# Triangular-inverse levels of the RWKV pair step: the transposed factor is taken from the inverse itself by identity matmuls, and the evacuation of the inverse is shared between the scalar and vector engines

A Trainium2 kernel in raw Bass, reviewed for correctness before it was run.

## The reference

~~~python
import jax, jax.numpy as jnp
from jax import lax
import numpy as np
D_MODEL = 1024
BATCH = 1
SEQ = 512
DEPTH = 1
CHUNK = 64
RWKV_HEADS = 16
RWKV_HEAD_DIM = 64
RWKV_DIM = RWKV_HEADS * RWKV_HEAD_DIM
DECAY_LORA = 64
ICL_LORA = 64
GATE_LORA = 128
RWKV_COLS = 3 * RWKV_DIM + DECAY_LORA + ICL_LORA + GATE_LORA
RWKV_SPLITS = (RWKV_DIM, 2 * RWKV_DIM, 3 * RWKV_DIM, 3 * RWKV_DIM + DECAY_LORA, 3 * RWKV_DIM + DECAY_LORA + ICL_LORA)
GN_EPS = 64e-5
ATT_HQ = 16
ATT_HKV = 4
ATT_GROUP = ATT_HQ // ATT_HKV
ATT_DH = 64
WINDOW = 128
WINDOW_CHUNKS = WINDOW // CHUNK
Q_COLS = ATT_HQ * ATT_DH
KV_COLS = ATT_HKV * ATT_DH
QKV_COLS = Q_COLS + 2 * KV_COLS
N_BRANCH = 2
GATE_COLS = N_BRANCH * D_MODEL
IN_COLS = RWKV_COLS + QKV_COLS + GATE_COLS
D_FF = 2816
CONV_WIDTH = 3
RMS_EPS = 1e-6
NEG_INF = -1e30
kernel_name = 'hybrid_rwkv7_swa_sink_convffn'
def rmsnorm(x, g):
    xf = x.astype(jnp.float32)
    y = xf * lax.rsqrt(jnp.mean(xf * xf, axis=-1, keepdims=True) + RMS_EPS)
    return (y * g.astype(jnp.float32)).astype(x.dtype)
def token_shift(z):
    return jnp.pad(z[:, :-1], ((0, 0), (1, 0), (0, 0)))
def rwkv7_time_mix(z, mu, w0, w2, a0, a2, g2, k_k, k_a, r_k, lnx_w, lnx_b):
    B, T, _ = z.shape
    f32 = jnp.float32
    z = z + (token_shift(z) - z) * mu
    r, k, v, zw, za, zg = jnp.split(z, RWKV_SPLITS, axis=-1)
    w_log = -jax.nn.softplus(-(w0 + jnp.tanh(zw) @ w2).astype(f32)) - 0.5
    decay = jnp.exp(-jnp.exp(w_log))
    a = jax.nn.sigmoid((a0 + za @ a2).astype(f32))
    g = jax.nn.sigmoid(zg) @ g2
    def heads(t):
        return t.reshape(B, T, RWKV_HEADS, RWKV_HEAD_DIM)
    kf = k.astype(f32)
    kk = heads(kf * k_k.astype(f32))
    kk = kk / jnp.maximum(jnp.sqrt(jnp.sum(kk * kk, axis=-1, keepdims=True)), 1e-12)
    k_mod = kf * (1.0 + (a - 1.0) * k_a.astype(f32))
    rh, wh, kh, vh, ah = heads(r.astype(f32)), heads(decay), heads(k_mod), heads(v.astype(f32)), heads(a)
    def tm(t):
        return jnp.swapaxes(t, 0, 1)
    def step(S, inp):
        r_t, w_t, k_t, v_t, aa_t, bb_t = inp
        sa = jnp.einsum('bhvk,bhk->bhv', S, aa_t)
        S = S * w_t[:, :, None, :] + sa[..., None] * bb_t[:, :, None, :] + v_t[..., None] * k_t[:, :, None, :]
        y_t = jnp.einsum('bhvk,bhk->bhv', S, r_t)
        return S, y_t
    S0 = jnp.zeros((B, RWKV_HEADS, RWKV_HEAD_DIM, RWKV_HEAD_DIM), f32)
    _, y = lax.scan(step, S0, (tm(rh), tm(wh), tm(kh), tm(vh), tm(-kk), tm(kk * ah)))
    y = tm(y)
    mean = jnp.mean(y, axis=-1, keepdims=True)
    var = jnp.mean(jnp.square(y - mean), axis=-1, keepdims=True)
    y = (y - mean) * lax.rsqrt(var + GN_EPS)
    y = y.reshape(B, T, RWKV_DIM) * lnx_w.astype(f32) + lnx_b.astype(f32)
    bonus = jnp.sum(rh * kh * r_k.astype(f32), axis=-1, keepdims=True) * vh
    y = (y + bonus.reshape(B, T, RWKV_DIM)) * g.astype(f32)
    return y.astype(z.dtype)
def window_sink_attention(q, k, v, sink):
    B, T, _ = q.shape
    f32 = jnp.float32
    n_chunks = T // CHUNK
    qb = q.reshape(B, n_chunks, CHUNK, ATT_HKV, ATT_GROUP, ATT_DH).astype(f32)
    kb = k.reshape(B, n_chunks, CHUNK, ATT_HKV, ATT_DH).astype(f32)
    vb = v.reshape(B, n_chunks, CHUNK, ATT_HKV, ATT_DH).astype(f32)
    pad = ((0, 0), (WINDOW_CHUNKS - 1, 0), (0, 0), (0, 0), (0, 0))
    kp = jnp.pad(kb, pad)
    vp = jnp.pad(vb, pad)
    keys = jnp.concatenate([kp[:, i:i + n_chunks] for i in range(WINDOW_CHUNKS)], axis=2)
    vals = jnp.concatenate([vp[:, i:i + n_chunks] for i in range(WINDOW_CHUNKS)], axis=2)
    key_chunk = (jnp.arange(n_chunks)[:, None] - (WINDOW_CHUNKS - 1)
                 + jnp.repeat(jnp.arange(WINDOW_CHUNKS), CHUNK)[None, :])
    valid = key_chunk >= 0
    s = jnp.einsum('bcqhgd,bckhd->bchgqk', qb, keys) * (ATT_DH ** -0.5)
    s = jnp.where(valid[None, :, None, None, None, :], s, NEG_INF)
    sink_logit = jnp.broadcast_to(sink.astype(f32).reshape(ATT_HKV, ATT_GROUP)[None, None, :, :, None, None],
                                  s.shape[:-1] + (1,))
    p = jax.nn.softmax(jnp.concatenate([s, sink_logit], axis=-1), axis=-1)[..., :-1]
    o = jnp.einsum('bchgqk,bckhd->bcqhgd', p, vals)
    return o.reshape(B, T, Q_COLS).astype(q.dtype)
def conv_ffn(h, w_up, conv_w, conv_b, w_down):
    T = h.shape[1]
    u = h @ w_up
    up = jnp.pad(u, ((0, 0), (CONV_WIDTH - 1, 0), (0, 0)))
    c = conv_b + sum(conv_w[i] * up[:, i:i + T] for i in range(CONV_WIDTH))
    gate, val = jnp.split(c, 2, axis=-1)
    return (jax.nn.silu(gate) * val) @ w_down
def setup_inputs(seed: int = 0) -> dict:
    key = jax.random.key(seed)
    ks = jax.random.split(key, 32)
    f32 = jnp.float32
    L = DEPTH
    def nrm(k, shape, scale):
        return jax.random.normal(k, shape, f32) * scale
    return {
        'x': nrm(ks[0], (BATCH, SEQ, D_MODEL), 1.0),
        'norm1_g': 1.0 + nrm(ks[1], (L, D_MODEL), 0.05),
        'w_in': nrm(ks[2], (L, D_MODEL, IN_COLS), D_MODEL ** -0.5),
        'rwkv_mu': jax.random.uniform(ks[3], (L, RWKV_COLS), f32),
        'w0': jax.random.uniform(ks[4], (L, RWKV_DIM), f32, -6.0, 0.0),
        'w2': nrm(ks[5], (L, DECAY_LORA, RWKV_DIM), 0.1),
        'a0': nrm(ks[6], (L, RWKV_DIM), 0.5),
        'a2': nrm(ks[7], (L, ICL_LORA, RWKV_DIM), ICL_LORA ** -0.5),
        'g2': nrm(ks[8], (L, GATE_LORA, RWKV_DIM), GATE_LORA ** -0.5),
        'k_k': 0.85 + nrm(ks[9], (L, RWKV_DIM), 0.05),
        'k_a': 1.0 + nrm(ks[10], (L, RWKV_DIM), 0.05),
        'r_k': nrm(ks[11], (L, RWKV_HEADS, RWKV_HEAD_DIM), 0.1),
        'lnx_w': 1.0 + nrm(ks[12], (L, RWKV_DIM), 0.05),
        'lnx_b': nrm(ks[13], (L, RWKV_DIM), 0.02),
        'b_qkv': nrm(ks[14], (L, QKV_COLS), 0.02),
        'attn_sink': nrm(ks[15], (L, ATT_HQ), 1.0),
        'gate_b': nrm(ks[16], (L, GATE_COLS), 0.1),
        'w_proj_a': nrm(ks[17], (L, RWKV_DIM, D_MODEL), RWKV_DIM ** -0.5),
        'w_proj_b': nrm(ks[18], (L, Q_COLS, D_MODEL), Q_COLS ** -0.5),
        'w_out': nrm(ks[19], (L, D_MODEL, D_MODEL), D_MODEL ** -0.5),
        'norm2_g': 1.0 + nrm(ks[20], (L, D_MODEL), 0.05),
        'w_up': nrm(ks[21], (L, D_MODEL, 2 * D_FF), D_MODEL ** -0.5),
        'conv_w': nrm(ks[22], (L, CONV_WIDTH, 2 * D_FF), CONV_WIDTH ** -0.5),
        'conv_b': nrm(ks[23], (L, 2 * D_FF), 0.02),
        'w_down': nrm(ks[24], (L, D_FF, D_MODEL), D_FF ** -0.5),
        'normf_g': 1.0 + nrm(ks[25], (D_MODEL,), 0.05),
    }
def reference(x, norm1_g, w_in, rwkv_mu, w0, w2, a0, a2, g2, k_k, k_a, r_k, lnx_w, lnx_b,
              b_qkv, attn_sink, gate_b, w_proj_a, w_proj_b, w_out, norm2_g, w_up, conv_w,
              conv_b, w_down, normf_g):
    for l in range(DEPTH):
        h = rmsnorm(x, norm1_g[l])
        z = h @ w_in[l]
        z_rwkv, z_qkv, z_gate = jnp.split(z, (RWKV_COLS, RWKV_COLS + QKV_COLS), axis=-1)
        z_qkv = z_qkv + b_qkv[l]
        q, k, v = jnp.split(z_qkv, (Q_COLS, Q_COLS + KV_COLS), axis=-1)
        gates = jax.nn.sigmoid(z_gate + gate_b[l])
        g_a, g_b = jnp.split(gates, N_BRANCH, axis=-1)
        y_a = rwkv7_time_mix(z_rwkv, rwkv_mu[l], w0[l], w2[l], a0[l], a2[l], g2[l],
                             k_k[l], k_a[l], r_k[l], lnx_w[l], lnx_b[l]) @ w_proj_a[l]
        y_b = window_sink_attention(q, k, v, attn_sink[l]) @ w_proj_b[l]
        x = x + (g_a * y_a + g_b * y_b) @ w_out[l]
        x = x + conv_ffn(rmsnorm(x, norm2_g[l]), w_up[l], conv_w[l], conv_b[l], w_down[l])
    return rmsnorm(x, normf_g)
_drawn_inputs = setup_inputs
def setup_inputs(seed=0):
    import zlib
    import numpy as np
    out = dict(_drawn_inputs(seed))
    spreads = {}
    factors = {'w2': 4.484,
     'k_k': 4.216,
     'k_a': 3.26,
     'lnx_w': 3.757,
     'lnx_b': 8.0,
     'b_qkv': 4.393,
     'attn_sink': 8.0,
     'gate_b': 4.425,
     'conv_b': 4.033}
    for name, (base, spread) in spreads.items():
        noise = np.random.default_rng([zlib.crc32(name.encode()), seed]).standard_normal(out[name].shape)
        drawn = base * np.exp(spread * noise) if base else spread * noise
        out[name] = __import__('jax').numpy.asarray(drawn.astype(out[name].dtype))
    for name, factor in factors.items():
        out[name] = (out[name] * factor).astype(out[name].dtype)
    return out
~~~

## The kernel before

This version passed the check below.

Parts that the change does not touch are left out, as marked.

~~~python
from contextlib import ExitStack, contextmanager
import numpy as np
import concourse.bass as bass
from concourse import mybir
F32 = mybir.dt.float32
F32R = mybir.dt.float32r
F16 = mybir.dt.float16
U32 = mybir.dt.uint32
ALU = mybir.AluOpType
ACT = mybir.ActivationFunctionType
AX = mybir.AxisListType.X
P = 128
T = 512
D = 1024
KT = D // P
NT = T // P
C = 128
HD = 64
PAIRS = 8
DFF = 2816
FT = DFF // P
RW = 3328
QKV = 1536
AC = 64
LEVELS = 7
CHAINED = 14
HALF_EXP = float(-0.5 * np.exp(-0.5))
NEG = -1e30
RAW, HL = 4, 2
N_AUX, N_QKV, N_RKV, N_GATE, N_PROJ, N_OUT, N_UP = 0, 2, 14, 38, 54, 70, 78
N_DOWN = N_UP + 2 * FT
N_END = N_DOWN + 3 * KT
DOWN_K = (8, 8, FT - 16)
PARAMS, N_PAR = {}, 0
# ... lines 35 to 39 left out
PAR_ROWS = (126, 88, 88)
# ... lines 41 to 55 left out
def build(nc, x, norm1_g, w_in, rwkv_mu, w0, w2, a0, a2, g2, k_k, k_a, r_k, lnx_w, lnx_b,
          b_qkv, attn_sink, gate_b, w_proj_a, w_proj_b, w_out, norm2_g, w_up, conv_w,
          conv_b, w_down, normf_g, out):
    with ExitStack() as ctx:
        def sb(name, shape, dt=F32):
            return ctx.enter_context(nc.sbuf_tensor(name, shape, dt))
        def sem(name):
            return ctx.enter_context(nc.semaphore(name))
# ... lines 64 to 94 left out
        K = 1024
# ... lines 96 to 108 left out
        XHL, ZR, QR, KVR = 0, 32 * K, 80 * K, 96 * K
        WR = KVR + 2 * 2 * (T + AC) * 4
# ... lines 111 to 195 left out
        gates = nc.dram_tensor("gates_scratch", (16, P, T), F32, kind="Internal").ap()
        ps = [ctx.enter_context(nc.psum_tensor(f"ps{b}", [P, T], F32)) for b in range(8)]
# ... lines 198 to 236 left out
        lora_ps = sem("lora_ps")
        sq_ready = sem("sq_ready")
        ss_ps = sem("ss_ps")
        norm_ready = sem("norm_ready")
        kex_ready = sem("kex_ready")
        kn_ps = sem("kn_ps")
        kqn_ready = sem("kqn_ready")
        tanh_ready = sem("tanh_ready")
        rel_ready = sem("rel_ready")
        exps_ready = sem("exps_ready")
        ops_ready = sem("ops_ready")
        hats_ready = sem("hats_ready")
        kmod_ready = sem("kmod_ready")
        removed_ready = sem("removed_ready")
        end_ready = sem("end_ready")
        rk_product = sem("rk_product")
        rk_ready = sem("rk_ready")
        g_ps = sem("g_ps")
        g_ready = sem("g_ready")
        tok_ps = sem("tok_ps")
        tok_ready = sem("tok_ready")
        vp_ready = sem("vp_ready")
        n1_ready = sem("n1_ready")
        n2_ready = sem("n2_ready")
        v_ps = sem("v_ps")
        v_ready = sem("v_ready")
        y_ps = sem("y_ps")
        y_ready = sem("y_ready")
        x_ps = sem("x_ps")
        x_ready = sem("x_ready")
        r_ps = sem("r_ps")
        r_ready = sem("r_ready")
        n_ps = sem("n_ps")
        xf_ready = sem("xf_ready")
        z_ps = sem("z_ps")
        z_ready = sem("z_ready")
        u_ps = sem("u_ps")
        u_ready = sem("u_ready")
        s_ps = sem("s_ps")
        s_ready = sem("s_ready")
        out_ps = sem("out_ps")
        y_copied = sem("y_copied")
        mean_ps = sem("mean_ps")
        yc_ready = sem("yc_ready")
        ysq_ready = sem("ysq_ready")
        var_ps = sem("var_ps")
        std_ready = sem("std_ready")
        vex_ready = sem("vex_ready")
        rstd_ps = sem("rstd_ps")
        bonus_ps = sem("bonus_ps")
        gmul_ps = sem("gmul_ps")
        yh_ready = sem("yh_ready")
        yl_ready = sem("yl_ready")
        mix_ready = sem("mix_ready")
        mh_ready = sem("mh_ready")
# ... lines 292 to 325 left out
        def flat(ap):
            return ap.rearrange("p a b -> p (a b)")
        def load_values(n, b):
            return (n - b) * 8 + 32
        block = ctx.enter_context(nc.Block())
        @block.sync
        def _(sp):
# ... lines 333 to 337 left out
            def by_k(b, src, kn=KT):
                h = kn // 2
                return [(raw[:, b, 0:h, :], src[:, 0:h]), (raw[:, b, h:kn, :], src[:, h:kn])]
            def by_col(b, lo, hi):
                return [(raw[:, b, :, 0:HD], lo), (raw[:, b, :, HD:P], hi)]
            for j in range(NT):
                sp.dma_start(xt[:, j, :], x_v[:, j, :]).then_inc(x_in[j], 16)
            for n in range(2):
                load(n, n, by_k(n, w_in_v[:, :, 3 * D + n * P:3 * D + (n + 1) * P]), reuse=False)
            o = PARAMS["bq"][0]
            bq, bk = b_qkv[0][0:D], b_qkv[0][D:QKV]
# ... lines 349 to 555 left out
        def _(act):
            chain = Chain(act, act_chain)
            def split(n, b, hb, first=False):
                act.wait_ge(loaded[b], load_values(n, b))
                if not first:
                    act.wait_ge(slot_done, n - 1)
                act.activation(flat(whi[:, hb]), flat(raw[:, b]), ACT.Copy).then_inc(w_hi, 1)
            def table(func):
                act.activation(spare[:, :], eps_col[:, 0:1], func)
# ... lines 565 to 578 left out
            act.wait_ge(par_t, 1)
            act.activation(par[:, :], ps[7][:, 0:N_PAR], ACT.Copy).then_inc(par_ready, 1)
            act.wait_ge(par_ready, 1)
            split(0, 0, 0, first=True)
# ... lines 583 to 587 left out
            def keep(dst, n, bank, mt):
                act.wait_ge(slot_done, n + 1)
                act.activation(dst, ps[bank][:, :], ACT.Copy, scale=omu[:, mt:mt + 1] if
                               isinstance(mt, int) else omu[:, bass.ds(mt, 1)]).then_inc(half_read, 1)
            act.wait_ge(consts, 2)
            act.wait_ge(par_ready, 2)
# ... lines 594 to 626 left out
            def values_back(c):
                act.wait_ge(vtok_ps, c + 1)
                act.activation(vtok[:, :, 0:4:3, :],
                               ps[4][:, 0:2 * P].rearrange("p (g h v) -> p g h v", g=2, h=2),
                               ACT.Copy).then_inc(vtok_ready, 1)
            def exponentials(c):
                act.wait_ge(sc_ready, c + 1)
# ... lines 634 to 656 left out
            def attend(i, c, w, follow=2):
# ... lines 658 to 665 left out
                for g in range(2):
                    act.activation(flat(pt[:, 4 * g:4 * g + 4, :]), ps[5 + g][:, :], ACT.Copy)\
                        .then_inc(pt_ready, 1)
                if follow > 0:
# ... lines 670 to 686 left out
            def key_square(n):
                act.activation(vfix[:, :], z[:, bass.ds(n + 16, 1), :], ACT.Copy)
                act.activation(t2[:, :], z[:, bass.ds(n + 8, 1), :], ACT.Square,
                               scale=pcol("kk", n)).then_inc(sq_ready, 1)
# ... lines 691 to 693 left out
            def key_norm_back(n):
                act.wait_ge(kn_ps, n + 1)
                act.activation(kqn[:, :], ps[6][:, :], ACT.Copy).then_inc(kqn_ready, 1)
            def decay_tanh(n):
                act.wait_ge(lora_ps, n * 2 + 1)
# ... lines 699 to 704 left out
            def exponentials_of(n, par2):
# ... lines 706 to 708 left out
                act.activation(e[:, :, 0:1], cum[:, :, C // 2 - 1:C // 2], ACT.Exp, scale=-1.0)
                act.activation(em[:, par2, :].unsqueeze(2), cum[:, :, C // 2 - 1:C // 2], ACT.Exp)
                act.activation(dtot[:, par2, :].unsqueeze(2), cum[:, :, C - 1:C], ACT.Exp)
                act.activation(ei[:, :], t0[:, :], ACT.Exp, scale=-1.0).then_inc(exps_ready, 1)
                table(ACT.Sqrt)
            def norm_head(d):
                act.wait_ge(out_ps, d + 1)
                act.activation(ysb[:, :], ps[6][:, :], ACT.Copy).then_inc(y_copied, 1)
            def norm_square(d):
                act.wait_ge(yc_ready, d + 1)
                act.activation(ysq[:, :], ysb[:, :], ACT.Square).then_inc(ysq_ready, 1)
            def deviation(d):
                act.wait_ge(var_ps, d + 1)
                act.activation(ystd[:, :], ps[4][:, 0:2 * NT], ACT.Sqrt, bias=eps_col[:, 1:2])\
                    .then_inc(std_ready, 1)
            def copies(n, d):
                if d is not None:
                    norm_head(d)
                act.wait_ge(g_ready, n * 8 + 4)
                act.activation(n1[:, :, :, :], gb[:, :, :, 0:C], ACT.Copy).then_inc(n1_ready, 1)
                if d is not None:
                    norm_square(d)
                act.wait_ge(tok_ps, n + 1)
                act.activation(flat(btok), ps[0][:, :], ACT.Copy).then_inc(tok_ready, 1)
                act.activation(flat(ktok), ps[1][:, :], ACT.Copy).then_inc(tok_ready, 1)
            def group(t, g):
                return t[:, 2 * g:2 * g + 2].rearrange("p j h t -> p (j h t)")
            def invert(n, par2, d, following=True):
                for lv in range(LEVELS):
                    for g in range(2):
                        act.wait_ge(x_ps, n * (2 * LEVELS) + (2 * lv + g + 1))
                        act.activation(group(xx, g), ps[2 * g + 1][:, :], ACT.Copy)\
                            .then_inc(x_ready, 1)
                    if lv == 0 and d is not None:
                        deviation(d)
                    if lv == 3 and following:
                        key_norm(n + 1)
                        table(ACT.Tanh)
                    if lv == 2:
                        act.wait_ge(rk_product, n + 1)
                        act.activation(z[:, bass.ds(n + 8, 1), :], z[:, bass.ds(n + 8, 1), :],
                                       ACT.Copy, scale=pcol("rk", n)).then_inc(rk_ready, 1)
                    if lv == 5 and following:
                        decay_tanh(n + 1)
                    if lv == 6 and following:
                        key_norm_back(n + 1)
                for g in range(2):
                    act.wait_ge(r_ps, n * 2 + g + 1)
                    act.activation(v1[:, 2 * g:2 * g + 2].rearrange("p j h t -> p (j h t)"),
                                   ps[2 * g][:, :], ACT.Copy).then_inc(r_ready, 1)
                if following:
                    rate_tanh(n + 1)
                    exponentials_of(n + 1, 1 - par2)
            def pcol(name, n):
                return par[:, bass.ds(n + PARAMS[name][0], 1)]
            def step(n, par2, following=True):
                copies(n, n - 1)
                if following:
                    key_square(n + 1)
                invert(n, par2, n - 1, following)
            key_square(0)
            key_norm(0)
            table(ACT.Tanh)
            decay_tanh(0)
            rate_tanh(0)
            key_norm_back(0)
            exponentials_of(0, 0)
            copies(0, None)
            key_square(1)
            invert(0, 0, None)
            with act.Fori(0, 3) as i:
                step(i * 2 + 1, 1)
                step(i * 2 + 2, 0)
            step(PAIRS - 1, 1, following=False)
            def hi_part(dst, src, i):
                act.activation(flat(dst[:, 2 * i:2 * i + 2]), flat(src[:, 2 * i:2 * i + 2]),
                               ACT.Copy).then_inc(yh_ready, 1)
            act.wait_ge(pair_done, 4)
            for i in range(2):
# ... lines 788 to 796 left out
            with act.Fori(0, 4) as i:
                for u in range(4):
# ... lines 799 to 804 left out
                    if u % 2:
                        act.wait_ge(mix_ready, m + 1)
                        act.activation(mh[:, bass.ds(m, 1), :], ta[:, u // 2, :], ACT.Copy)\
                            .then_inc(mh_ready, 1)
            with act.Fori(0, 2) as i:
                for u in range(4):
# ... lines 811 to 815 left out
                    act.activation(sq1[:, 0, :], ps[u % 2][:, :], ACT.Square)\
                        .then_inc(sq1_ready, 1)
                    act.activation(x1[:, bass.ds(m, 1), :], ps[u % 2][:, :], ACT.Copy)\
                        .then_inc(ps_free, 1)
                split(i * 4 + N_OUT + 5, 3, 1)
# ... lines 821 to 824 left out
            for k in range(KT):
                act.wait_ge(xs_ready, k + 1)
                act.activation(xnh[:, k, :], sq1[:, k % 2, :], ACT.Copy,
                               scale=col["gn2"][:, k:k + 1]).then_inc(xnh_ready, 1)
            with act.Fori(0, FT // 2) as i:
                for u in range(4):
# ... lines 831 to 838 left out
                    if u % 2 == 0:
                        act.wait_ge(ps_free, n + 1)
                        act.activation(cg[:, :], cg[:, :], ACT.Silu).then_inc(silu_ready, 1)
                    else:
                        act.wait_ge(h_ready, j + 1)
                        act.activation(hh[:, bass.ds(j, 1), :], cv[:, :], ACT.Copy)\
# ... lines 845 to 869 left out
        def _(dve):
# ... lines 871 to 895 left out
            def shift(dst, n, bank, mt):
                dve.wait_ge(half_read, n + 1 if isinstance(n, int) and n < 2 else n - (N_RKV - 2) + 1)
                dve.scalar_tensor_tensor(dst[:, 1:T], ps[bank][:, 0:T - 1],
                                         par[:, bass.ds(mt + om, 1)], dst[:, 1:T], ALU.mult,
                                         ALU.add).then_inc(ps_free, 1)
            split(2, 2, 0)
            shift(mixed[:, 0, :], 0, 0, 24)
# ... lines 903 to 940 left out
            with dve.Fori(1, 6) as i:
                for u in range(4):
                    rkv(i, u)
            def attend(i, c, w, last=False):
                if not last:
                    maxima(c + 1)
# ... lines 947 to 973 left out
            def prepare(n, par2):
# ... lines 975 to 979 left out
                def rates():
                    dve.wait_ge(tanh_ready, n * 2 + 2)
                    chain(dve.tensor_scalar(t1[:, :], t1[:, :], 0.5, 0.5, ALU.mult, ALU.add))
                def factor():
                    chain(dve.tensor_scalar(t2[:, :], t1[:, :], 1.0, pcol("ka", n), ALU.subtract,
                                            ALU.mult))
                def modified():
                    dve.scalar_tensor_tensor(kmod[:, :], t2[:, :], 1.0, k_p, ALU.add, ALU.mult)\
                        .then_inc(kmod_ready, 1)
                def removed():
                    chain(dve.tensor_tensor(t1[:, :], kkn[:, :], t1[:, :], ALU.mult))
                def a_tilde():
                    dve.wait_ge(exps_ready, n + 1)
                    if isinstance(n, int) and n == 0:
                        dve.wait_ge(consts, 3)
                        for u in range(2):
# ... lines 996 to 999 left out
                def r_tilde():
                    dve.tensor_tensor(ar[:, par2, :, C:2 * C], chunks(r_p), e[:, :, 1:C + 1],
                                      ALU.mult)
                def padded(dst, src, h, last=False):
                    def piece():
                        hs = slice(h * HD, (h + 1) * HD)
                        ins = dve.tensor_tensor(dst[hs, h, :], src[hs, :], ei[hs, :], ALU.mult)
                        if last:
                            ins.then_inc(ops_ready, 1)
                    return piece
                return [key, rates, factor, modified, removed, a_tilde, r_tilde,
                        padded(bp, t1, 0), padded(bp, t1, 1), padded(kp, kmod, 0),
                        padded(kp, kmod, 1, last=True)]
# ... lines 1013 to 1017 left out
            def spread(dst, src):
                return dve.tensor_copy(dst[:, :].rearrange("p (u v) -> p u v", v=HD),
                                       src[:, :].unsqueeze(2).to_broadcast([P, 2 * NT, HD]))
            def key_norms(n):
                dve.wait_ge(norm_ready, n + 1)
# ... lines 1023 to 1029 left out
            def masked(n, f):
                dst = (gb, gk)[f // 4][:, f % 4]
                dve.wait_ge(g_ps, n * 8 + f + 1)
                dve.memset(carrier[:, f:f + 1], 0.0)
                dve.copy_predicated(dst, causal[:, :].bitcast(U32).unsqueeze(1)
                                    .to_broadcast([P, 2, 2 * C]),
                                    ps[f % 4][:, :].rearrange("p (h t) -> p h t", h=2))\
                    .then_inc(g_ready, 1)
            def centre(d):
                dve.wait_ge(mean_ps, d + 1)
                dve.tensor_tensor(ysb[:, :], ysb[:, :], ps[4][:, :], ALU.subtract)\
                    .then_inc(yc_ready, 1)
            def add_bonus(d):
                dve.wait_ge(bonus_ps, d + 1)
                chain(dve.tensor_tensor(tile(d + 8), tile(d + 16), ps[5][:, :], ALU.mult))
            def scaled_output(d):
                dve.wait_ge(rstd_ps, d + 1)
                chain(dve.scalar_tensor_tensor(ysb[:, :], ysb[:, :], pcol("lw", d), ps[4][:, :],
                                               ALU.mult, ALU.mult))
            def with_bonus(d):
                chain(dve.scalar_tensor_tensor(ysb[:, :], ysb[:, :], pcol("lb", d), tile(d + 8),
                                               ALU.add, ALU.add))
            def gated(d):
                dve.wait_ge(gmul_ps, d + 1)
                dve.tensor_tensor(tile(d), ysb[:, :], ps[7][:, :], ALU.mult).then_inc(pair_done, 1)
            def invert(n, d, following=True):
                for lv in range(LEVELS):
                    for g in range(2):
                        dve.wait_ge(v_ps, n * (2 * LEVELS) + (2 * lv + g + 1))
                        mask = level_mask[:, lv, :].unsqueeze(1).to_broadcast([P, 4, C])
                        dve.tensor_tensor(v1[:, 2 * g:2 * g + 2].rearrange("p j h t -> p (j h) t"),
                                          ps[2 * g][:, :].rearrange("p (u t) -> p u t", t=C),
                                          mask, ALU.mult).then_inc(v_ready, 1)
                    for g in range(2):
                        yg = yy[:, 2 * g:2 * g + 2].rearrange("p j h t -> p (j h) t")
                        dve.wait_ge(y_ps, n * (2 * LEVELS) + (2 * lv + g + 1))
                        dve.tensor_tensor(yg, ps[2 * g][:, :].rearrange("p (u t) -> p u t", t=C),
                                          yg if lv else
                                          ident16[:, :].unsqueeze(1).to_broadcast([P, 4, C]),
                                          ALU.add).then_inc(y_ready, 1)
                    if lv == 1 and d is not None:
                        deviations(d)
                    if lv == 4 and following:
                        key_norms(n + 1)
                    if lv >= 2 and lv < 6 and d is not None:
                        (add_bonus, scaled_output, with_bonus, gated)[lv - 2](d)
                if following:
                    decays(n + 1)
                for g in range(2):
                    dve.wait_ge(n_ps, n * 2 + g + 1)
                    dve.tensor_tensor(xf[:, 2 * g:2 * g + 2].rearrange("p j h t -> p (j h t)"),
                                      ps[2 * g][:, :],
                                      xx[:, 2 * g:2 * g + 2].rearrange("p j h t -> p (j h t)"),
                                      ALU.add).then_inc(xf_ready, 1)
            def scan(d, par2, pieces):
                pieces = list(pieces)
                def fill():
                    if pieces:
                        pieces.pop(0)()
                dve.memset(state[:, :], 0.0)
                dve.memset(stm[:, :], 0.0).then_inc(s_ready, 1)
                for j in range(NT):
                    dve.wait_ge(z_ps, d * NT + j + 1)
                    dve.tensor_copy(zp[:, 0:4:3, :],
                                    ps[4 + j % 2][:, 0:P].rearrange("p (h v) -> p h v", h=2))\
                        .then_inc(z_ready, 1)
                    fill()
# ... lines 1097 to 1101 left out
                    if j < NT - 1:
                        dve.wait_ge(s_ps, d * (NT - 1) + j + 1)
                        chain(dve.scalar_tensor_tensor(state[:, :], state[:, :],
                                                       dtot[:, par2, j:j + 1],
                                                       ps[4 + j % 2][:, 0:P], ALU.mult, ALU.add))
                        dve.scalar_tensor_tensor(stm[:, :], state[:, :], em[:, par2, j + 1:j + 2],
                                                 headones[:, :], ALU.mult, ALU.mult)\
# ... lines 1109 to 1129 left out
            with chain.loop(3, 2 * CHAINED) as i:
                step(i * 2 + 1, 1)
                step(i * 2 + 2, 0)
            step(PAIRS - 1, 1, following=False)
            def y_lo(t, i):
                dst, src, hi = ((yal, z, yah), (ybl, q, ybh))[t]
# ... lines 1136 to 1149 left out
            with dve.Fori(0, 4) as i:
                for u in range(4):
# ... lines 1152 to 1158 left out
                    else:
# ... lines 1160 to 1162 left out
                        dve.tensor_tensor(ta[:, u // 2, :], ta[:, u // 2, :], gs[:, u // 2, 1, :],
                                          ALU.add).then_inc(mix_ready, 1)
                        dve.wait_ge(mh_ready, m + 1)
                        lo_part(ml[:, bass.ds(m, 1), :], ta[:, u // 2, :].unsqueeze(1),
# ... lines 1167 to 1197 left out
            with chain.loop(FT // 2, 4) as i:
                for u in range(4):
# ... lines 1200 to 1207 left out
                    dve.scalar_tensor_tensor(
                        c[:, 2:T], ps[u % 2][:, 0:T - 2],
                        par[:, bass.ds(j + (PARAMS["cw0"][0] + half), 1)], c[:, 2:T],
                        ALU.mult, ALU.add).then_inc(ps_free, 1)
                    if u % 2:
                        dve.wait_ge(ps_free, n + 1)
# ... lines 1214 to 1245 left out
            dve.wait_ge(y_sq, KT)
            dve.tensor_reduce(stat[:, 0:4], ysums[:, :, :], AX, ALU.add).then_inc(ysum_ready, 1)
            dve.wait_ge(y_rms, 1)
            dve.reciprocal(stat[:, 8:12], stat[:, 4:8]).then_inc(ysum_ready, 1)
# ... lines 1250 to 1255 left out
        def _(pe):
# ... lines 1257 to 1289 left out
            for n in range(2):
                product(n, n % 2, n % 2, xs(xh), xs(xl),
                        ready=(lambda k: pe.wait_ge(xl_ready, k + 1)) if n == 0 else None)
            def tiles(i, n0):
                for u in range(4):
# ... lines 1295 to 1316 left out
            with pe.Fori(1, 6) as i:
                tiles(i, N_RKV)
            def attend(i, c, w, last=False):
                n = i * 4 + N_GATE + 2 * w
                pe.wait_ge(probs_ready, c + 1)
# ... lines 1322 to 1346 left out
            pe.wait_ge(o_done, 8)
            L2 = 2 * LEVELS
            def decay_lora(n):
                pe.wait_ge(lora_copied, n + 1)
# ... lines 1351 to 1355 left out
            def by_token(bank, src, heads):
                for j in range(NT):
                    ins = pe.matmul(ps[bank][:, 2 * j:2 * j + 2], src[:, j * C:(j + 1) * C],
                                    heads[:, 0:P:HD], start=True, stop=True)
                return ins
            def turned(bank, src):
                for j in range(NT):
                    ins = pe.transpose(ps[bank][:, j * P:(j + 1) * P], src[:, j * P:(j + 1) * P],
                                       ident[:, :])
                return ins
            def key_sums(n):
                pe.wait_ge(sq_ready, n + 1)
# ... lines 1368 to 1386 left out
                    .then_inc(gmul_ps, 1)
            def norm_var(d):
                pe.wait_ge(ysq_ready, d + 1)
                by_token(4, ysq, headmean).then_inc(var_ps, 1)
            def scores(n, par2, d):
                pe.wait_ge(ops_ready, n + 1)
                for f in range(8):
                    src, j = (bp, kp)[f // 4], f % 4
                    if f == 4 and d is not None:
                        norm_mean(d)
                    if f >= 4:
                        pe.wait_ge(g_ready, n * 8 + f - 3)
                    for h in range(2):
                        ins = pe.matmul(ps[f % 4][:, h * 2 * C:(h + 1) * 2 * C],
                                        src[:, h, j * C:(j + 1) * C], ar[:, par2, j, :],
                                        start=True, stop=True)
                    ins.then_inc(g_ps, 1)
                if d is not None:
                    norm_var(d)
                pe.wait_ge(hats_ready, n + 1)
                pe.wait_ge(g_ready, n * 8 + 8)
                for b, src in ((0, t2), (1, t0), (2, vfix)):
                    ins = turned(b, src)
                ins.then_inc(tok_ps, 1)
                if d is not None:
                    bonus(d)
            def invert(n, d, following=True):
                pe.wait_ge(n1_ready, n + 1)
                for lv in range(LEVELS):
                    if lv == 1 and d is not None:
                        gate(d)
                    if lv == 2 and d is not None:
                        deviations(d)
                    if lv == 3 and following:
                        key_sums(n + 1)
                    if lv == 5 and following:
                        decay_lora(n + 1)
                    if lv == 6 and following:
                        key_norms(n + 1)
                    for g in range(2):
                        if lv == 0:
                            if g == 0:
                                pe.wait_ge(tok_ready, n * 2 + 1)
                            else:
                                pe.wait_ge(vp_ready, n + 1)
                        else:
                            pe.wait_ge(y_ready, n * L2 + (2 * (lv - 1) + g + 1))
                        for u in range(4):
                            j, h = 2 * g + u // 2, u % 2
                            ins = pe.matmul(ps[2 * g][:, u * C:(u + 1) * C], n1[:, j, h, :],
                                            yy[:, j, h, :] if lv else ident16[:, :],
                                            start=True, stop=True)
                        ins.then_inc(v_ps, 1)
                    for g in range(2):
                        pe.wait_ge(v_ready, n * L2 + (2 * lv + g + 1))
                        if lv:
                            pe.wait_ge(x_ready, n * L2 + (2 * (lv - 1) + g + 1))
                        elif g == 0:
                            pe.wait_ge(tok_ready, n * 2 + 2)
                        for u in range(4):
                            j, h = 2 * g + u // 2, u % 2
                            ins = pe.matmul(ps[2 * g][:, u * C:(u + 1) * C],
                                            xx[:, j, h, :] if lv else ident16[:, :],
                                            v1[:, j, h, :], start=True, stop=True)
                        ins.then_inc(y_ps, 1)
                        for u in range(4):
                            j, h = 2 * g + u // 2, u % 2
                            x_u = xx[:, j, h, :] if lv else ident16[:, :]
                            o = ps[2 * g + 1][:, u * C:(u + 1) * C]
                            pe.matmul(o, ident16[:, :], x_u, start=True, stop=False)
                            ins = pe.matmul(o, v1[:, j, h, :], x_u, start=False, stop=True)
                        ins.then_inc(x_ps, 1)
                if following:
                    if d is not None:
                        pe.wait_ge(pair_done, n)
                    rate_lora(n + 1)
                pe.wait_ge(n2_ready, n + 1)
                for g in range(2):
                    pe.wait_ge(y_ready, n * L2 + (2 * (LEVELS - 1) + g + 1))
                    pe.wait_ge(x_ready, n * L2 + (2 * (LEVELS - 1) + g + 1))
                    for u in range(4):
                        j, h = 2 * g + u // 2, u % 2
                        o = ps[2 * g][:, u * C:(u + 1) * C]
                        pe.matmul(o, ident16[:, :], ident16[:, :], start=True, stop=False)
                        pe.matmul(o, nident16[:, :], yy[:, j, h, :], start=False, stop=False)
                        pe.matmul(o, n1[:, j, h, :], yy[:, j, h, :], start=False, stop=False)
                        ins = pe.matmul(o, n2[:, j, h, :], yy[:, j, h, :], start=False, stop=True)
                    ins.then_inc(r_ps, 1)
                for g in range(2):
                    pe.wait_ge(r_ready, n * 2 + g + 1)
                    for u in range(4):
                        j, h = 2 * g + u // 2, u % 2
                        ins = pe.matmul(ps[2 * g][:, u * C:(u + 1) * C], v1[:, j, h, :],
                                        xx[:, j, h, :], start=True, stop=True)
                    ins.then_inc(n_ps, 1)
            def scan(d, par2):
                pe.wait_ge(s_ready, d * NT + 1)
                for j in range(NT):
                    v_h = [flat(vp[:, j, 2 * h:2 * h + 2, :]) for h in range(2)]
                    z_h = [flat(zp[:, 2 * h:2 * h + 2, :]) for h in range(2)]
                    u_h = [flat(up[:, 2 * h:2 * h + 2, :]) for h in range(2)]
                    zb, ub, yb = ps[4 + j % 2][:, 0:P], ps[5 - j % 2][:, 0:P], \
                        ps[6][:, j * C:(j + 1) * C]
                    for h in range(2):
                        pe.matmul(zb, gk[:, j, h, 0:C], v_h[h], start=h == 0, stop=False)
                    if j:
                        pe.wait_ge(s_ready, d * NT + j + 1)
                    pe.matmul(zb, ar[:, par2, j, 0:C], stm[:, :], start=False, stop=True)\
                        .then_inc(z_ps, 1)
                    pe.matmul(yb, stm[:, :], ar[:, par2, j, C:2 * C], start=True, stop=False)
                    for h in range(2):
                        pe.matmul(yb, v_h[h], gk[:, j, h, C:2 * C], start=False, stop=False)
                    pe.wait_ge(z_ready, d * NT + j + 1)
                    pe.matmul(ub, xf[:, j, 0, :], z_h[0], start=True, stop=False)
                    pe.matmul(ub, xf[:, j, 1, :], z_h[1], start=False, stop=True)\
                        .then_inc(u_ps, 1)
                    if j < NT - 1:
                        pe.matmul(zb, ktok[:, j, :], vp[:, j, 0:4:3, :], start=True, stop=False)
                    pe.wait_ge(u_ready, d * NT + j + 1)
                    if j < NT - 1:
                        pe.matmul(zb, btok[:, j, :], up[:, 0:4:3, :], start=False, stop=True)\
                            .then_inc(s_ps, 1)
                    pe.matmul(yb, u_h[0], gb[:, j, 0, C:2 * C], start=False, stop=False)
                    ins = pe.matmul(yb, u_h[1], gb[:, j, 1, C:2 * C], start=False, stop=True)
                ins.then_inc(out_ps, 1)
            def step(n, par2, following=True):
# ... lines 1513 to 1523 left out
            with pe.Fori(0, 3) as i:
                step(i * 2 + 1, 1)
                step(i * 2 + 2, 0)
            step(PAIRS - 1, 1, following=False)
            pe.wait_ge(xf_ready, 2 * PAIRS)
            scan(PAIRS - 1, 1)
# ... lines 1530 to 1534 left out
            with pe.Fori(0, 4) as i:
                for u in range(4):
                    n = i * 4 + N_PROJ + u
                    hi, lo = ((yah, yal), (ybh, ybl))[u % 2]
                    product(n, u % 2, u % 2, xs(hi), xs(lo), tile_n=n,
                            ready=(lambda k: pe.wait_ge(yl_ready, 4 * u + k // 2 + 1))
                            if u < 2 else None)
            with pe.Fori(0, 2) as i:
                for u in range(4):
                    n, m = i * 4 + N_OUT + u, i * 4 + u
                    def residual():
                        pe.wait_ge(xblk_in[u % 2], (i * 2 + u // 2) * 16 + 16)
                        for j in range(NT):
                            pe.matmul(ps[u % 2][:, j * P:(j + 1) * P], xblk[:, u % 2, j, :],
                                      ident[:, :], start=False, stop=False)
                    product(n, u % 2, u % 2, xs(mh), xs(ml), tile_n=n, before_last=residual,
                            ready=(lambda k: pe.wait_ge(ml_ready, k + 1)) if u == 0 else None)
            pe.wait_ge(acc_ready, 9)
            for j in range(NT):
# ... lines 1554 to 1561 left out
            with pe.Fori(0, FT // 2) as i:
                for u in range(4):
                    n = i * 4 + N_UP + u
                    product(n, u % 2, u % 2, xs(xnh), xs(xnl), tile_n=n,
                            ready=(lambda k: pe.wait_ge(xnl_ready, k + 1)) if u == 0 else None)
            def turn_output(t, b):
                pe.wait_ge(ps_free, t + (N_DOWN + 1))
# ... lines 1569 to 1584 left out
_INS = ["x", "norm1_g", "w_in", "rwkv_mu", "w0", "w2", "a0", "a2", "g2", "k_k", "k_a", "r_k",
        "lnx_w", "lnx_b", "b_qkv", "attn_sink", "gate_b", "w_proj_a", "w_proj_b", "w_out",
        "norm2_g", "w_up", "conv_w", "conv_b", "w_down", "normf_g"]
def kernel(**inputs):
# ... lines 1589 to 1592 left out
    for name in _INS:
        a = np.ascontiguousarray(inputs[name])
        arrays[f"in_{name}"] = a
        args.append(nc.dram_tensor(f"in_{name}", a.shape, mybir.dt.from_np(a.dtype),
                                   kind="ExternalInput").ap())
    args.append(nc.dram_tensor("out", (1, T, D), F32, kind="ExternalOutput").ap())
# ... lines 1599 to 1601 left out
~~~

## The change

Each level of the block inverse used to update both Y (`yy`) and its transpose X (`xx`) by separate products. The new code updates only Y and obtains X as `yy` transposed through an identity matmul, issued right after the V product so that it overlaps the vector engine's masking. Level 0 needs no second product, because Y is simply the identity plus the masked V. For later levels group 0 accumulates identity·Y in PSUM and is copied out by the scalar engine, while group 1 is still added on the vector engine, so the two groups finish in parallel.

~~~diff
--- before.py
+++ after.py
@@ -260,9 +260,10 @@
         n2_ready = sem("n2_ready")
         v_ps = sem("v_ps")
         v_ready = sem("v_ready")
         y_ps = sem("y_ps")
-        y_ready = sem("y_ready")
+        y_start = sem("y_start")
+        y_ready = [sem(f"y_ready{g}") for g in range(2)]
         x_ps = sem("x_ps")
         x_ready = sem("x_ready")
         r_ps = sem("r_ps")
         r_ready = sem("r_ready")
@@ -733,13 +734,18 @@
                 act.activation(flat(ktok), ps[1][:, :], ACT.Copy).then_inc(tok_ready, 1)
             def group(t, g):
                 return t[:, 2 * g:2 * g + 2].rearrange("p j h t -> p (j h t)")
             def invert(n, par2, d, following=True):
-                for lv in range(LEVELS):
+                def transposed(lv):
                     for g in range(2):
                         act.wait_ge(x_ps, n * (2 * LEVELS) + (2 * lv + g + 1))
                         act.activation(group(xx, g), ps[2 * g + 1][:, :], ACT.Copy)\
                             .then_inc(x_ready, 1)
+                for lv in range(LEVELS):
+                    if lv:
+                        transposed(lv - 1)
+                        act.wait_ge(y_ps, n * (2 * LEVELS - 2) + (2 * lv - 1))
+                        act.activation(group(yy, 0), ps[0][:, :], ACT.Copy).then_inc(y_ready[0], 1)
                     if lv == 0 and d is not None:
                         deviation(d)
                     if lv == 3 and following:
                         key_norm(n + 1)
@@ -751,8 +757,9 @@
                     if lv == 5 and following:
                         decay_tanh(n + 1)
                     if lv == 6 and following:
                         key_norm_back(n + 1)
+                transposed(LEVELS - 1)
                 for g in range(2):
                     act.wait_ge(r_ps, n * 2 + g + 1)
                     act.activation(v1[:, 2 * g:2 * g + 2].rearrange("p j h t -> p (j h t)"),
                                    ps[2 * g][:, :], ACT.Copy).then_inc(r_ready, 1)
@@ -1059,15 +1066,20 @@
                         mask = level_mask[:, lv, :].unsqueeze(1).to_broadcast([P, 4, C])
                         dve.tensor_tensor(v1[:, 2 * g:2 * g + 2].rearrange("p j h t -> p (j h) t"),
                                           ps[2 * g][:, :].rearrange("p (u t) -> p u t", t=C),
                                           mask, ALU.mult).then_inc(v_ready, 1)
-                    for g in range(2):
-                        yg = yy[:, 2 * g:2 * g + 2].rearrange("p j h t -> p (j h) t")
-                        dve.wait_ge(y_ps, n * (2 * LEVELS) + (2 * lv + g + 1))
-                        dve.tensor_tensor(yg, ps[2 * g][:, :].rearrange("p (u t) -> p u t", t=C),
-                                          yg if lv else
-                                          ident16[:, :].unsqueeze(1).to_broadcast([P, 4, C]),
-                                          ALU.add).then_inc(y_ready, 1)
+                    if lv == 0:
+                        for g in range(2):
+                            yg, vg = (t[:, 2 * g:2 * g + 2].rearrange("p j h t -> p (j h) t")
+                                      for t in (yy, v1))
+                            dve.wait_ge(v_ready, n * (2 * LEVELS) + (g + 1))
+                            dve.tensor_tensor(yg, vg, ident16[:, :].unsqueeze(1).to_broadcast(
+                                [P, 4, C]), ALU.add).then_inc(y_start, 1)
+                    else:
+                        yg = yy[:, 2:4].rearrange("p j h t -> p (j h) t")
+                        dve.wait_ge(y_ps, n * (2 * LEVELS - 2) + 2 * lv)
+                        dve.tensor_tensor(yg, ps[2][:, :].rearrange("p (u t) -> p u t", t=C),
+                                          yg, ALU.add).then_inc(y_ready[1], 1)
                     if lv == 1 and d is not None:
                         deviations(d)
                     if lv == 4 and following:
                         key_norms(n + 1)
@@ -1410,8 +1422,19 @@
                 ins.then_inc(tok_ps, 1)
                 if d is not None:
                     bonus(d)
             def invert(n, d, following=True):
+                def y_written(g, lv):
+                    if lv == 1:
+                        pe.wait_ge(y_start, n * 2 + g + 1)
+                    else:
+                        pe.wait_ge(y_ready[g], n * (LEVELS - 1) + (lv - 1))
+                def transposed(g):
+                    for u in range(4):
+                        j, h = 2 * g + u // 2, u % 2
+                        ins = pe.matmul(ps[2 * g + 1][:, u * C:(u + 1) * C], yy[:, j, h, :],
+                                        ident16[:, :], start=True, stop=True)
+                    return ins
                 pe.wait_ge(n1_ready, n + 1)
                 for lv in range(LEVELS):
                     if lv == 1 and d is not None:
                         gate(d)
@@ -1429,42 +1452,40 @@
                                 pe.wait_ge(tok_ready, n * 2 + 1)
                             else:
                                 pe.wait_ge(vp_ready, n + 1)
                         else:
-                            pe.wait_ge(y_ready, n * L2 + (2 * (lv - 1) + g + 1))
+                            y_written(g, lv)
                         for u in range(4):
                             j, h = 2 * g + u // 2, u % 2
                             ins = pe.matmul(ps[2 * g][:, u * C:(u + 1) * C], n1[:, j, h, :],
                                             yy[:, j, h, :] if lv else ident16[:, :],
                                             start=True, stop=True)
                         ins.then_inc(v_ps, 1)
+                        if lv:
+                            if lv == 1 and g == 0:
+                                pe.wait_ge(tok_ready, n * 2 + 2)
+                            transposed(g).then_inc(x_ps, 1)
+                    if lv == 0:
+                        continue
                     for g in range(2):
                         pe.wait_ge(v_ready, n * L2 + (2 * lv + g + 1))
-                        if lv:
-                            pe.wait_ge(x_ready, n * L2 + (2 * (lv - 1) + g + 1))
-                        elif g == 0:
-                            pe.wait_ge(tok_ready, n * 2 + 2)
+                        pe.wait_ge(x_ready, n * L2 + (2 * (lv - 1) + g + 1))
                         for u in range(4):
                             j, h = 2 * g + u // 2, u % 2
-                            ins = pe.matmul(ps[2 * g][:, u * C:(u + 1) * C],
-                                            xx[:, j, h, :] if lv else ident16[:, :],
-                                            v1[:, j, h, :], start=True, stop=True)
+                            o = ps[2 * g][:, u * C:(u + 1) * C]
+                            if g == 0:
+                                pe.matmul(o, ident16[:, :], yy[:, j, h, :], start=True, stop=False)
+                            ins = pe.matmul(o, xx[:, j, h, :], v1[:, j, h, :], start=g == 1,
+                                            stop=True)
                         ins.then_inc(y_ps, 1)
-                        for u in range(4):
-                            j, h = 2 * g + u // 2, u % 2
-                            x_u = xx[:, j, h, :] if lv else ident16[:, :]
-                            o = ps[2 * g + 1][:, u * C:(u + 1) * C]
-                            pe.matmul(o, ident16[:, :], x_u, start=True, stop=False)
-                            ins = pe.matmul(o, v1[:, j, h, :], x_u, start=False, stop=True)
-                        ins.then_inc(x_ps, 1)
                 if following:
                     if d is not None:
                         pe.wait_ge(pair_done, n)
                     rate_lora(n + 1)
                 pe.wait_ge(n2_ready, n + 1)
                 for g in range(2):
-                    pe.wait_ge(y_ready, n * L2 + (2 * (LEVELS - 1) + g + 1))
-                    pe.wait_ge(x_ready, n * L2 + (2 * (LEVELS - 1) + g + 1))
+                    y_written(g, LEVELS)
+                    transposed(g).then_inc(x_ps, 1)
                     for u in range(4):
                         j, h = 2 * g + u // 2, u % 2
                         o = ps[2 * g][:, u * C:(u + 1) * C]
                         pe.matmul(o, ident16[:, :], ident16[:, :], start=True, stop=False)
@@ -1472,8 +1493,9 @@
                         pe.matmul(o, n1[:, j, h, :], yy[:, j, h, :], start=False, stop=False)
                         ins = pe.matmul(o, n2[:, j, h, :], yy[:, j, h, :], start=False, stop=True)
                     ins.then_inc(r_ps, 1)
                 for g in range(2):
+                    pe.wait_ge(x_ready, n * L2 + (2 * (LEVELS - 1) + g + 1))
                     pe.wait_ge(r_ready, n * 2 + g + 1)
                     for u in range(4):
                         j, h = 2 * g + u // 2, u % 2
                         ins = pe.matmul(ps[2 * g][:, u * C:(u + 1) * C], v1[:, j, h, :],
~~~

## The check

The check is the build for the chip, then a run in the instruction-level simulator with its race detector on. The run must end, and the outputs must be finite and agree with the reference within bounds. The ways it can end:

A. it passes
B. a data race: two accesses to the same memory (SBUF, PSUM or DRAM) that nothing orders, a PSUM bank conflict among them
C. a semaphore race: a wait that different increments can meet, or an increment or clear that is not ordered with a wait and can change what the wait sees
D. deadlock or hang: instructions wait on each other for ever, whether the build finds the cycle, the simulator stops, or the run times out
E. NaN or inf turns up in an output or on the way
F. wrong values: finite, but they differ from the reference by more than the check allows
G. a read of memory that was never written or still holds another tile's data, or an access out of bounds
H. the build refuses the kernel: no space, an operand or instruction that the hardware rules do not allow, or a check of the builder such as low-precision accumulation
I. the chip stops the program with an error

## The review, before the run

**Semaphore counts per pair (LEVELS = 7).**
- `x_ps`: two at each of levels 1–6 plus two at the tail gives 14. ACT's `transposed(lv)` waits for `n*14 + 2*lv+g+1`, and index lv is issued by PE at level lv+1 or at the tail, so it matches.
- `y_ps`: levels 1–6 give 12. ACT waits for `n*12 + 2*lv-1` (group 0) and DVE for `n*12 + 2*lv` (group 1). Both agree with PE's order g=0, g=1.
- `y_ready[0]` has only ACT as its source and `y_ready[1]` only DVE, six each. `y_written` asks for `n*6 + lv-1`, which runs 1..6 for lv 2..7.
- `y_start`: two per pair, asked as `n*2+g+1`.
- `v_ps`, `v_ready` and `x_ready` stay at 14.
- No `chain(...)` call is added or removed on DVE, so `CHAINED = 14` still holds in `chain.loop`.

**`yy` group 0, now written by two engines.** DVE writes it at level 0 and ACT at levels 1–6. PE reads it in the V product, in `transposed(0)` and in the identity matmul of the Y phase. All three precede the `y_ps` increment that ACT waits on. PE's next read waits on `y_ready[0]`. DVE's write for the next pair follows `v_ps`, which PE issues after its tail reads of `yy`.

**`yy` group 1.** DVE reads and rewrites it in place. Its previous write reaches it again through `y_written(1, lv)` → PE → `y_ps`, so the same-engine read-after-write is ordered.

**`v1` at level 0.** DVE reads what it has just written. `dve.wait_ge(v_ready, n * (2 * LEVELS) + (g + 1))` closes that. Its level-1 overwrite follows `v_ps`, which follows `y_start`.

**Banks 0 and 2.** PE no longer waits on `v_ready` at level 0. At level 1 it waits on `y_start`, which DVE raises only after its own `v_ready` wait, so DVE's level-0 PSUM read is finished. At later levels PE's Y write waits on `v_ready`, and the next V write waits on `y_ready[g]`, raised by whichever engine read that bank.

**Banks 1 and 3.**
- The first write moves to level 1. Bank 1 is guarded by the relocated `tok_ready, n * 2 + 2`, and bank 3 by `g_ready, n * 8 + 8` in `scores`.
- Each later transpose follows the previous level's `x_ready` wait.
- The tail's two copies are awaited before the `n_ps` products.

**`xx`.** ACT overwrites index lv only after the PE transpose at level lv+1, which comes after the Y phase that read the old contents. For the next pair, `y_start` on DVE comes after the `xf` addition that reads `xx`.

**Interleaved work.**
- ACT's `deviation(d)` now runs before any `x_ps` wait, but `var_ps` orders its bank-4 read. The previous reader of `ystd` precedes `yc_ready`.
- PE's `gate(d)` at level 1 loses the implicit level-0 `v_ready` wait. The bank-7 readers visible or implied (`gated` through `pair_done`, the rate tanh through `ops_ready`) are already ordered.
- `key_norm`, `decay_tanh` and `key_norm_back` wait on PE work issued at the start of the same level, before the `y_ps` that ACT passes.

**Deadlock.** At level lv PE emits V0, X0, V1, X1, then Y0, Y1. ACT consumes X0, X1, Y0; DVE consumes V0, V1, Y1. There is no cycle. At the tail ACT takes both transposes and then both `r_ps`, and PE waits on neither between them.

**Accumulation flags.** Group 0 opens with the identity matmul (`start=True`), and the second product has `start=g == 1`, false there. Group 1 has a single matmul that starts. Each u finishes before the next start clears the bank's bits. The Trainium skill's page on PSUM says such a clear leaves the data intact.

**Values.** `matmul(yy, ident16)` gives Yᵀ. Y + Y·V matches the old update, and level 0 is I + V1. X is now the exact transpose of the rounded Y, so the final residual correction is at least as consistent as before.

**Build.** AP shapes repeat forms already accepted, and two net semaphores are added.

**Least trust:** the omitted lines. They could hold another use of `y_ready`, which is now a list, or a bank hand-off near `gate(d)` that leaned on the removed level-0 wait.

A 88%, B 4%, C 1%, D 2%, E 0.5%, F 2%, G 0.5%, H 1.5%, I 0.5%

Forecast: A

## The result

The version passed the check.

## Why

The check passed, and the printed lines explain the ordering inside the inverse.

**One producer per semaphore.** Group 0 of `yy` is now finished by ACT at levels 1 to 6, and group 1 by DVE. With one shared `y_ready`, an ACT and a DVE increment could meet each other's wait. The change uses `y_ready = [sem(f"y_ready{g}") for g in range(2)]` and a separate `y_start` for level 0. `y_written` asks for `n * 2 + g + 1` at level 1 and `n * (LEVELS - 1) + (lv - 1)` after it. With seven levels that is two and six increments per pair, as raised.

**The rebased counts.** PE skips the Y phase at level 0 through `continue`, so `y_ps` rises 12 times per pair, not 14. ACT waits for `n * (2 * LEVELS - 2) + (2 * lv - 1)` and DVE for `n * (2 * LEVELS - 2) + 2 * lv`. For pair 0 at level 1 these are 1 and 2. The old base of 14 would have asked for too much from pair 1 on. `x_ps` keeps 14: two at each of levels 1 to 6 and two at the tail.

**Banks 0 and 2 after level 0.** The PE wait on `v_ready` is gone there. DVE reads the bank to make `v1`, waits for `v_ready`, and only then raises `y_start`. PE waits on `y_start` before the level-1 V product overwrites the bank. That DVE wait also covers its own read of `v1`. Without it the addition would read `v1` with nothing ordering the producing write.

**Banks 1 and 3.** Their first write moved to level 1. Bank 1 still holds the `ktok` source, so `tok_ready, n * 2 + 2` moved with it. Later transposes follow the previous level's `x_ready` wait in the Y phase.

**The tail.** `x_ready` at the last level is awaited just before the products that read `xx`. PE now creates that last transpose at the tail, before the `r_ps` matmuls. Had the wait stayed at the top of the first tail loop, PE would have waited for a copy of a matmul it had not yet issued, while ACT waited in `transposed(LEVELS - 1)` for `x_ps`. Had it been dropped, the order would have rested on the `r_ready` wait alone, since ACT issues its `xx` copies before the copies that raise `r_ready`.

**Buffers across engines.** DVE writes group 0 of `yy` for the next pair only after `v_ps`, which PE raises after its tail reads. ACT overwrites `xx` only after PE's transposes, which follow `y_start`, and DVE raises that after the `xf` addition that reads `xx`.

**Values.** Level 0 reduces to identity plus masked V, as before. From level 1, group 0 is identity·`yy` with `start=True` followed by `xx`ᵀ·`v1` with `start=g == 1`, false there. Had the second matmul also started, it would have overwritten the Y term instead of adding. `matmul(yy, ident16)` yields the transpose that the old code updated separately.

**Not settled.** Declarations of `yy`, `xx` and `v1`, the bodies of `gate` and of the `step` of PE and of DVE, and several bank hand-offs are left out. The pass covers them without explaining them. No margin of error and no time is shown, so any gain in speed is not shown.

## On a chip

No run on a chip is shown. The Trainium skill's page on PSUM says that two engines on the same bank and quadrant at once raise an error. By the printed code, ACT's reads of bank 0 and DVE's reads of bank 2 stay apart from each other and behind semaphores from PE's writes, but the left-out hand-offs rest only on the simulator's race detector.

## The review in hindsight

The forecast was right. Two steps decided it. The first was counting each semaphore per pair: 14 for `x_ps`, 12 for `y_ps`, six per `y_ready[g]` and two for `y_start`. The second was finding what replaced the removed level-0 `v_ready` wait, namely `y_start`, raised by DVE only after its own `v_ready` wait. Following `v1` to `dve.wait_ge(v_ready, n * (2 * LEVELS) + (g + 1))` closed the one new same-engine read after write.

A few lines claim more than the print supports. "X is now the exact transpose of the rounded Y" depends on the dtypes of `yy` and `xx`, whose declarations are left out. The sentence that the previous reader of `ystd` precedes `yc_ready` quotes no line for that reader. The bank-7 argument around `gate(d)` rests partly on order that the review itself calls implied. It did name the left-out lines and that hand-off as the place of least trust, so the confidence was stated fairly.

## What to carry to other kernels

When work on one buffer is divided between two engines and an increment of one could meet the wait meant for the other, give each producer its own semaphore, and recompute the base and the offset of every wait when a loop drops some of its increments. When a phase is skipped or moved, list each wait that stood in it and find the line that now orders the same bank or buffer. On an engine that both produces a copy's source and reads the copy, check that the wait on the copy comes after the producing instruction and before the first read.
